# Vector-engine waits in the per-level score merge of the HGRN2 intra-chunk attention

A Trainium2 kernel in raw Bass, reviewed for correctness before it was run.

## The reference

~~~python
import jax, jax.numpy as jnp
from jax import lax
import numpy as np
D_MODEL = 1024
BATCH = 1
SEQ = 1024
DEPTH = 2
CHUNK = 64
N_A_LAYERS = DEPTH // 2
N_B_LAYERS = DEPTH - N_A_LAYERS
HG_HEADS = 8
HG_EXPAND = 128
HG_F_DIM = HG_HEADS * HG_EXPAND
HG_V_DIM = D_MODEL
HG_HEAD_V = HG_V_DIM // HG_HEADS
HG_IN_DIM = 2 * HG_F_DIM + 2 * HG_V_DIM
SW_Q_HEADS = 16
SW_KV_HEADS = 4
SW_HEAD_DIM = D_MODEL // SW_Q_HEADS
SW_GROUP = SW_Q_HEADS // SW_KV_HEADS
SW_KV_DIM = SW_KV_HEADS * SW_HEAD_DIM
WINDOW = 128
WINDOW_CHUNKS = WINDOW // CHUNK
D_FF = 4 * D_MODEL
EPS = 1e-6
kernel_name = "hgrn2_yoco_swa_sink_hybrid"
def _rmsnorm(x, gain):
    xf = x.astype(jnp.float32)
    y = xf * lax.rsqrt(jnp.mean(xf * xf, axis=-1, keepdims=True) + EPS)
    return (y * gain.astype(jnp.float32)).astype(x.dtype)
def _modulate(h, shift, scale):
    return h * (1 + scale[:, None, :]) + shift[:, None, :]
def _hgrn2_chunk_scan(q, k, v, log_f):
    B, T, H, DK = q.shape
    DV = v.shape[-1]
    nc = T // CHUNK
    def to_chunks(a):
        return a.reshape(B, nc, CHUNK, H, a.shape[-1]).transpose(1, 0, 3, 2, 4)
    qc, kc, vc, gc = to_chunks(q), to_chunks(k), to_chunks(v), to_chunks(log_f)
    causal = jnp.tril(jnp.ones((CHUNK, CHUNK), dtype=bool))
    def step(S, inp):
        q_, k_, v_, g_ = inp
        b = jnp.cumsum(g_, axis=2)
        o_inter = jnp.einsum('bhtk,bhkv->bhtv', q_ * jnp.exp(b), S)
        diff = b[:, :, :, None, :] - b[:, :, None, :, :]
        decay = jnp.exp(jnp.where(causal[:, :, None], diff, -jnp.inf))
        scores = jnp.einsum('bhtk,bhsk,bhtsk->bhts', q_, k_, decay)
        o_intra = jnp.einsum('bhts,bhsv->bhtv', scores, v_)
        b_last = b[:, :, -1, :]
        S = jnp.exp(b_last)[..., None] * S + jnp.einsum(
            'bhsk,bhsv->bhkv', k_ * jnp.exp(b_last[:, :, None, :] - b), v_)
        return S, o_inter + o_intra
    S0 = jnp.zeros((B, H, DK, DV), jnp.float32)
    _, o = lax.scan(step, S0, (qc, kc, vc, gc))
    return o.transpose(1, 0, 3, 2, 4).reshape(B, T, H, DV)
def _hgrn2_mixer(h, w_in, w_out, g_norm, lb):
    B, T, _ = h.shape
    proj = h @ w_in
    zq, zf, zi, zg = jnp.split(proj, [HG_F_DIM, 2 * HG_F_DIM, 2 * HG_F_DIM + HG_V_DIM], axis=-1)
    zf = zf.astype(jnp.float32)
    lb = lb.astype(jnp.float32)
    log_f = jnp.logaddexp(jnp.log(lb), jnp.log1p(-lb) + jax.nn.log_sigmoid(zf))
    k = (1.0 - lb) * jax.nn.sigmoid(-zf)
    q = jax.nn.silu(zq.astype(jnp.float32))
    heads = lambda a: a.reshape(B, T, HG_HEADS, -1)
    o = _hgrn2_chunk_scan(heads(q), heads(k), heads(zi.astype(jnp.float32)), heads(log_f))
    o = o * lax.rsqrt(jnp.mean(o * o, axis=-1, keepdims=True) + EPS) * g_norm.astype(jnp.float32)
    o = o * jax.nn.silu(heads(zg.astype(jnp.float32)))
    return o.reshape(B, T, HG_V_DIM).astype(h.dtype) @ w_out
def _band(a, nc):
    pad = jnp.pad(a, ((0, 0), (WINDOW_CHUNKS - 1, 0), (0, 0), (0, 0), (0, 0)))
    return jnp.concatenate([pad[:, j:j + nc] for j in range(WINDOW_CHUNKS)], axis=2)
def _shared_kv(x, c_act, kv_ada_w, kv_ada_b, kv_norm, kv_w, kv_b):
    B, T, _ = x.shape
    nc = T // CHUNK
    shift, scale = jnp.split(c_act @ kv_ada_w + kv_ada_b, 2, axis=-1)
    h = _modulate(_rmsnorm(x, kv_norm), shift, scale)
    k, v = jnp.split(h @ kv_w + kv_b, 2, axis=-1)
    shp = (B, nc, CHUNK, SW_KV_HEADS, SW_HEAD_DIM)
    return _band(k.reshape(shp), nc), _band(v.reshape(shp), nc)
def _swa_sink_mixer(h, k_band, v_band, w_q, b_q, w_o, sinks):
    B, T, _ = h.shape
    nc = T // CHUNK
    q = (h @ w_q + b_q).reshape(B, nc, CHUNK, SW_KV_HEADS, SW_GROUP, SW_HEAD_DIM)
    s = jnp.einsum('bnqhgd,bnkhd->bhgnqk', q, k_band).astype(jnp.float32) * (SW_HEAD_DIM ** -0.5)
    key_chunk = jnp.arange(nc)[:, None] - (WINDOW_CHUNKS - 1) + jnp.arange(WINDOW_CHUNKS)[None, :]
    valid = jnp.repeat(key_chunk >= 0, CHUNK, axis=1)
    s = jnp.where(valid[:, None, :], s, -jnp.inf)
    sink = jnp.broadcast_to(
        sinks.astype(jnp.float32).reshape(1, SW_KV_HEADS, SW_GROUP, 1, 1, 1), s.shape[:-1] + (1,))
    p = jax.nn.softmax(jnp.concatenate([s, sink], axis=-1), axis=-1)[..., :-1]
    o = jnp.einsum('bhgnqk,bnkhd->bnqhgd', p.astype(v_band.dtype), v_band).reshape(B, T, D_MODEL)
    return o @ w_o
def setup_inputs(seed: int = 0) -> dict:
    key = jax.random.key(seed)
    ks = jax.random.split(key, 24)
    n = lambda k, shape, s: jax.random.normal(k, shape, jnp.float32) * s
    D = D_MODEL
    return {
        "x": n(ks[0], (BATCH, SEQ, D), 1.0),
        "c": n(ks[1], (BATCH, D), 1.0),
        "ada_w": n(ks[2], (DEPTH, D, 6 * D), 0.5 * D ** -0.5),
        "ada_b": n(ks[3], (DEPTH, 6 * D), 0.02),
        "norm_mix": 1.0 + n(ks[4], (DEPTH, D), 0.02),
        "norm_mlp": 1.0 + n(ks[5], (DEPTH, D), 0.02),
        "mlp_w1": n(ks[6], (DEPTH, D, D_FF), D ** -0.5),
        "mlp_w2": n(ks[7], (DEPTH, D_FF, D), D_FF ** -0.5),
        "hg_w_in": n(ks[8], (N_A_LAYERS, D, HG_IN_DIM), D ** -0.5),
        "hg_w_out": n(ks[9], (N_A_LAYERS, HG_V_DIM, D), HG_V_DIM ** -0.5),
        "hg_g_norm": 1.0 + n(ks[10], (N_A_LAYERS, HG_HEAD_V), 0.02),
        "hg_lb_gamma": n(ks[11], (N_A_LAYERS, HG_F_DIM), 1.0),
        "kv_ada_w": n(ks[12], (D, 2 * D), 0.5 * D ** -0.5),
        "kv_ada_b": n(ks[13], (2 * D,), 0.02),
        "kv_norm": 1.0 + n(ks[14], (D,), 0.02),
        "kv_w": n(ks[15], (D, 2 * SW_KV_DIM), D ** -0.5),
        "kv_b": n(ks[16], (2 * SW_KV_DIM,), 0.02),
        "sw_w_q": n(ks[17], (N_B_LAYERS, D, SW_Q_HEADS * SW_HEAD_DIM), D ** -0.5),
        "sw_b_q": n(ks[18], (N_B_LAYERS, SW_Q_HEADS * SW_HEAD_DIM), 0.02),
        "sw_w_o": n(ks[19], (N_B_LAYERS, SW_Q_HEADS * SW_HEAD_DIM, D), (SW_Q_HEADS * SW_HEAD_DIM) ** -0.5),
        "sw_sinks": n(ks[20], (N_B_LAYERS, SW_Q_HEADS), 1.0),
        "final_norm": 1.0 + n(ks[21], (D,), 0.02),
    }
def reference(x, c, ada_w, ada_b, norm_mix, norm_mlp, mlp_w1, mlp_w2, hg_w_in, hg_w_out,
              hg_g_norm, hg_lb_gamma, kv_ada_w, kv_ada_b, kv_norm, kv_w, kv_b,
              sw_w_q, sw_b_q, sw_w_o, sw_sinks, final_norm):
    c_act = jax.nn.silu(c)
    lb_cum = jnp.cumsum(jax.nn.softmax(hg_lb_gamma.astype(jnp.float32), axis=0), axis=0)
    lbs = jnp.maximum(lb_cum - lb_cum[0:1], 0.0)
    k_band = v_band = None
    for l in range(DEPTH):
        sh1, sc1, g1, sh2, sc2, g2 = jnp.split(c_act @ ada_w[l] + ada_b[l], 6, axis=-1)
        h = _modulate(_rmsnorm(x, norm_mix[l]), sh1, sc1)
        if l < N_A_LAYERS:
            y = _hgrn2_mixer(h, hg_w_in[l], hg_w_out[l], hg_g_norm[l], lbs[l])
        else:
            b = l - N_A_LAYERS
            y = _swa_sink_mixer(h, k_band, v_band, sw_w_q[b], sw_b_q[b], sw_w_o[b], sw_sinks[b])
        x = x + g1[:, None, :] * y
        h = _modulate(_rmsnorm(x, norm_mlp[l]), sh2, sc2)
        x = x + g2[:, None, :] * (jnp.square(jax.nn.relu(h @ mlp_w1[l])) @ mlp_w2[l])
        if l == N_A_LAYERS - 1:
            k_band, v_band = _shared_kv(x, c_act, kv_ada_w, kv_ada_b, kv_norm, kv_w, kv_b)
    return _rmsnorm(x, final_norm)
_drawn_inputs = setup_inputs
def setup_inputs(seed=0):
    import zlib
    import numpy as np
    out = dict(_drawn_inputs(seed))
    spreads = {}
    factors = {'norm_mix': 8.0,
     'norm_mlp': 4.596,
     'hg_g_norm': 8.0,
     'kv_ada_b': 8.0,
     'kv_norm': 8.0,
     'kv_b': 64.0,
     'sw_b_q': 22.281,
     'sw_sinks': 8.0,
     'final_norm': 7.791}
    for name, (base, spread) in spreads.items():
        noise = np.random.default_rng([zlib.crc32(name.encode()), seed]).standard_normal(out[name].shape)
        drawn = base * np.exp(spread * noise) if base else spread * noise
        out[name] = __import__('jax').numpy.asarray(drawn.astype(out[name].dtype))
    for name, factor in factors.items():
        out[name] = (out[name] * factor).astype(out[name].dtype)
    return out
~~~

## The kernel before

This version passed the check below.

Parts that the change does not touch are left out, as marked.

~~~python
import concourse.bass as bass
from concourse import mybir
from contextlib import ExitStack
P = 128
T = 1024
D = 1024
KT = D // P
HALF = 512
NHALF = T // HALF
HEADS = 8
NCH = T // P
LEVELS = 7
DEPTH = 2
D_FF = 4096
GROUP = 2
NGROUPS = D_FF // P // GROUP
KV_TILES = 2
QCH = 64
EPS = 1e-6
UNIT = 1024
ADA_N = 256
ADA_KH = 4
ADA_CHUNKS = (6 * D * DEPTH + 2 * D) // ADA_N
ADA_FIRST = 2 * D // ADA_N
SCORE_SCALE = 64 ** -0.5
U_HGRN = HEADS * 4 + HEADS
U_MLP = 2 * D_FF // P
U_ATT = 4 + 8 + 8
N_UNITS = U_HGRN + DEPTH * U_MLP + U_ATT
COLS = {}
# ... lines 31 to 36 left out
N_COLS = _at
SH1, SC1, G1, SH2, SC2, G2, KSH, KSC, SH1B, SC1B, G1B, SH2B, SC2B, G2B = (8 * i for i in range(14))
HG_PAIR = dict(unit=10, tile=16, set0=8, set1=8, aux=10, head=2, ada=8, red=2, rs=2)
MLP_TWO = dict(unit=8, tile=20, set0=10, set1=10, hid=4)
MLP_TWO_ADA = dict(MLP_TWO, aux=2, ada=8, red=2)
def ada_count(n):
    return n("ada", ADA_FIRST * KT, ADA_KH)
class Counts:
    def __init__(self):
        self.n = dict.fromkeys(("unit", "tile", "set0", "set1", "aux", "head", "ada", "red",
                                "rs", "hid", "sqadd", "xn", "h", "norm"), 0)
        self.i, self.per, self.start = None, {}, None
# ... lines 49 to 62 left out
def build(nc, xT, weights, ada, cols, ident_in, masks_in, outT):
    f32, f32r, u8 = mybir.dt.float32, mybir.dt.float32r, mybir.dt.uint8
    ALU, ACT, AX = mybir.AluOpType, mybir.ActivationFunctionType, mybir.AxisListType
    ctx = ExitStack()
    with ctx:
        def sb(name, shape, dt=f32):
            return ctx.enter_context(nc.sbuf_tensor(name, shape, dt))
        def sem(name):
            return ctx.enter_context(nc.semaphore(name))
# ... lines 72 to 119 left out
        acc = [ctx.enter_context(nc.psum_tensor(f"acc{s}", [P, T], f32)) for s in range(2)]
        lev = ctx.enter_context(nc.psum_tensor("lev", [P, T], f32))
        aux = ctx.enter_context(nc.psum_tensor("aux", [P, T], f32))
# ... lines 123 to 142 left out
        q_sig, g_sig = sem("q_sig"), sem("g_sig")
        lev_ready, lev_copied, merged = sem("lev_ready"), sem("lev_copied"), sem("merged")
        state_done, a_zero = sem("state_done"), sem("a_zero")
        osq_done, osq_summed = sem("osq_done"), sem("osq_summed")
# ... lines 147 to 160 left out
        FP_AT = {1: None}
# ... lines 162 to 167 left out
        MLP_LOOP = (NGROUPS - 2) // 2
# ... lines 169 to 216 left out
        def _(eng):
# ... lines 218 to 299 left out
            def part_hi():
                e = (n.n["head"] + 1) % 2
                eng.wait_ge(aux_free, n("aux"))
                eng.activation(o_hi[:, e, :], g_b, ACT.Copy).then_inc(ohi_done, 1)
            def slot_i():
                split_hi()
                load_ada()
                take(n.n["tile"] % 2)
                ge(eng, osq_summed, n("head"))
                eng.activation(vt_b, acc_now(), ACT.Copy).then_inc(acc_free[set_now()], 1)
                n.add("ada")
                n.add("unit")
            def slot_g():
# ... lines 313 to 317 left out
                take(n.n["tile"] % 2)
                ge(eng, o_split, n("head"))
                eng.activation(g_b, acc_now(), ACT.Sigmoid).then_inc(g_sig, 1)
                n.add("ada")
                n.add("unit")
                n.add("head")
            def slot_m(tiles, last=False):
                if not last:
# ... lines 326 to 479 left out
        def _(eng):
# ... lines 481 to 547 left out
            def scores(j):
                if j == 0:
                    eng.wait_ge(acc_free[1], n("set1"))
                    eng.wait_ge(gates_done, n("head", 2, 2))
                    ge(eng, lev_copied, n("head", 0, 8))
                    for c in range(NCH):
                        ins = eng.matmul(lev[:, c * P:(c + 1) * P], k_b[:, c * P:(c + 1) * P],
                                         q_b[:, c * P:(c + 1) * P], start=True, stop=True)
                else:
                    L = 2 ** (j - 1)
                    bank = (j - 1) % 2
                    eng.wait_ge(merged, n("head", j, 8))
                    eng.wait_ge(lev_copied, n("head", max(1, j - 1), 8))
                    for c in range(NCH):
                        right = halves(q_b[:, c * P:(c + 1) * P], L)[:, :, 1, :]
                        at = bank * HALF + c * 64
                        ins = eng.matmul(lev[:, at:at + 64].rearrange("p (b l) -> p b l", l=L),
                                         k_b[:, c * P:(c + 1) * P], right, start=True, stop=True)
                ins.then_inc(lev_ready, 1)
            def turn_8(src, m=NCH, first=0):
                aux_take()
# ... lines 569 to 575 left out
            def turn_k():
                eng.wait_ge(merged, n("head", 0, 8))
                turn_8(k_b)
            def updates():
# ... lines 580 to 584 left out
            def head_out():
                eng.wait_ge(lev_copied, n("head", 0, 8))
                aux_take()
                for c in range(NCH):
# ... lines 589 to 602 left out
            def pair(first):
                for e in range(2):
# ... lines 605 to 610 left out
                    if e == 0 and not first:
                        out_pair(n("head"))
                    unit(h_hi_k, h_lo_k, 1, None,
                         {0: lambda: scores(3), 1: turn_v, 2: lambda: scores(4),
                          4: lambda: scores(5), 6: lambda: scores(6), 7: lambda: scores(7)})
                    n.add("head")
                    n.add("ada", 4)
            pair(True)
# ... lines 619 to 681 left out
                if b:
                    eng.wait_ge(p_exp, b)
                for a in range(2):
                    for c in range(2):
                        n0 = 2 * m + c
                        key = QCH * max(n0 - 1, 0)
                        for gp in range(2):
                            at = a * HALF + c * 256 + gp * P
                            ins = eng.matmul(lev[:, at:at + P],
                                             qT[64 * a:64 * a + 64, p, n0, 2 * gp:2 * gp + 2, :]
                                             .rearrange("p g q -> p (g q)"),
                                             kT[64 * a:64 * a + 64, p, key:key + P],
                                             start=True, stop=True)
                ins.then_inc(s_ready, 1)
            def att_turn(b):
                eng.wait_ge(p_done, b + 1)
                if b == 0:
                    eng.wait_ge(aux_free, v_turned)
                else:
                    eng.wait_ge(att_done, b)
                for j in range(8):
                    ins = eng.transpose(aux[:, j * P:(j + 1) * P], p_b[:, j * P:(j + 1) * P], ident[:, :])
                ins.then_inc(t_ready, 1)
            def att_out(b):
                p, m = b // 8, b % 8
                eng.wait_ge(pt_done, b + 1)
                for a in range(2):
                    for c in range(2):
                        v = v_al[:, m, :] if c or not m else v_sh[:, m - 1, :]
                        hd = (2 * p + a) * 64
                        ins = eng.matmul(aux[64 * a:64 * a + 64, c * 256:(c + 1) * 256],
                                         v[:, hd:hd + 64],
                                         pt_b[:, a * HALF + c * 256:a * HALF + (c + 1) * 256],
                                         start=True, stop=True)
                ins.then_inc(o_ready, 1)
            def two_batches(b):
                def nxt(b):
                    if b + 1 not in (8, 16):
                        att_scores(b + 1)
                return {0: (lambda: att_scores(b)) if b % 8 == 0 else (lambda: None),
                        2: lambda: att_turn(b), 3: lambda: (att_out(b), nxt(b)),
                        6: lambda: att_turn(b + 1), 7: lambda: (att_out(b + 1), nxt(b + 1))}
            for j in range(4):
                unit(h_hi_k, h_lo_k, 1, None, two_batches(2 * j))
            def o_ready_k(p):
                def ready(d, k):
                    if d == 0:
                        eng.wait_ge(h_ready, n("h", 4 * p + k + 1))
                return ready
            for p in range(2):
                for j in range(4):
                    unit(lambda k: h_hi[:, 4 * p + k, :], lambda k: h_lo[:, 4 * p + k, :], 2,
                         o_ready_k(p), two_batches(8 + 2 * j) if p == 0 else None)
            n.add("h", KT)
            norm()
            n.add("h", KT)
            mlp(False)
            norm()
        @block.vector
        def _(eng):
            n = Counts()
            def split_lo(ahead=1):
                s = (n.n["unit"] + ahead) % 2
                eng.wait_ge(hi_split, n("unit", ahead + 1))
                eng.tensor_tensor(w_lo[:, s, :], raw[:, s, :], w_hi[:, s, :].bitcast(f32), ALU.subtract)\
                   .then_inc(lo_split, 1)
            def take():
                eng.wait_ge(acc_ready, n("tile", 1))
                s = n.n["tile"] % 2
                n.add("tile")
                n.add(f"set{s}")
                return s
            def ada_unit():
                i = n.n["ada"] % 4
                s, g = n.n["ada"] % 2, n.n["ada"] // 4 % 2
                eng.wait_ge(ada_in[s], n("ada", 8 * (2 - s), 8))
                dst = ada_acc[:, g, (i // 2) * ADA_N:(i // 2 + 1) * ADA_N]
                for k in range(ADA_KH):
                    kk = (i % 2) * ADA_KH + k
                    src = ada_raw[:, s, k * ADA_N:(k + 1) * ADA_N]
                    cv = cact[:, kk:kk + 1]
                    if kk == 0:
                        ins = eng.tensor_scalar(dst, src, cv, None, ALU.mult)
                    else:
                        eng.wait_ge(ada_step, ada_steps(k))
                        ins = eng.scalar_tensor_tensor(out=dst, in0=src, scalar=cv, in1=dst,
                                                       op0=ALU.mult, op1=ALU.add)
                    ins.then_inc(ada_step, 1)
                n.add("ada")
            def ada_steps(k):
                return n("ada", ADA_FIRST * KT + k, ADA_KH)
            def mod_cols(at):
                ins = eng.tensor_tensor(modv[:, bass.ds(n("red", 16, 4), 4)], aux[:, at:at + 4],
                                        vecs[:, bass.ds(n("red", 16 + COLS["adab"], 4), 4)], ALU.add)
                n.add("red")
                return ins
            def stream(gate_at, d):
                s = take()
                eng.scalar_tensor_tensor(out=x[:, d, :], in0=acc[s][:, :],
                                         scalar=modv[:, gate_at + d:gate_at + d + 1], in1=x[:, d, :],
                                         op0=ALU.mult, op1=ALU.add)\
                   .then_inc(acc_free[s], 1)
            def norm():
                for k in range(1, KT):
                    eng.wait_ge(sq_done, n("sqadd", k + 1))
                    if k == 1:
                        eng.tensor_tensor(acc_b, sq_b[0], sq_b[1], ALU.add)\
                           .then_inc(sq_added, 2)
                    else:
                        eng.wait_ge(sq_added, n("sqadd", k))
                        eng.tensor_tensor(acc_b, acc_b, sq_b[k % 2], ALU.add).then_inc(sq_added, 1)
                n.add("sqadd", KT)
                n.add("aux")
                s = n.n["rs"] % 2
                eng.wait_ge(aux_ready, n("aux"))
                eng.tensor_scalar(ms[:, s, :], aux[:, 0:8], 1.0 / D, EPS, ALU.mult, ALU.add)\
                   .then_inc(ms_ready, 1)
                eng.wait_ge(rstd_ready, n("rs", 1))
                n.add("rs")
                eng.tensor_tensor(diag_b.rearrange("p (c t) -> p c t", t=P),
                                  ident[:, :].rearrange("p (o t) -> p o t", o=1).broadcast_to([P, NCH, P]),
                                  rstd[:, s, :].rearrange("p (c o) -> p c o", o=1).broadcast_to([P, NCH, P]),
                                  ALU.mult).then_inc(aux_free, 1)
                n.add("aux")
            def rb_ready():
                eng.wait_ge(aux_free, n("aux"))
            def gains(row, name, scale_at):
                eng.tensor_scalar(small[:, 4 + row, :], modv[:, scale_at:scale_at + 8], 1.0, None, ALU.add)\
                   .then_inc(gain_done, 1)
                eng.wait_ge(gain_done, 2 * row + 1)
                eng.tensor_tensor(gain[:, row, :], small[:, 4 + row, :], col(name, 0, 8), ALU.mult)\
                   .then_inc(gain_done, 1)
            def apply():
                for k in range(KT + 1):
                    if k < KT:
                        if k >= 2:
                            eng.wait_ge(hf_done, n("xn", k - 1))
                        eng.tensor_tensor(xn_b[k % 2], x[:, k, :], rb_b, ALU.mult).then_inc(xn_done, 1)
                    if k:
                        j = k - 1
                        eng.wait_ge(hhi_done, n("h", j + 1))
                        eng.tensor_tensor(h_lo[:, j, :], hf_b[j % 2], h_hi[:, j, :].bitcast(f32),
                                          ALU.subtract).then_inc(h_ready, 1)
                n.add("h", KT)
                n.add("xn", KT)
            eng.wait_ge(const_in, 48)
            eng.wait_ge(c_sig, 1)
            eng.tensor_tensor(cact[:, :], col("c", 0, 8), small[:, 0, :], ALU.mult).then_inc(c_act_done, 1)
            eng.tensor_tensor(small[:, 1, :], col("gamma", 0, 8), col("gamma", 0, 8), ALU.subtract)\
               .then_inc(lb_step, 1)
            eng.wait_ge(lb_exp, 1)
            eng.reciprocal(small[:, 3, :], small[:, 2, :]).then_inc(lb_step, 1)
            eng.wait_ge(lb_step, 2)
            eng.tensor_tensor(small[:, 3, :], small[:, 3, :], small[:, 2, :], ALU.mult).then_inc(lb_step, 1)
            eng.wait_ge(lb_step, 3)
            eng.tensor_tensor(lb[:, :], small[:, 3, :], small[:, 3, :], ALU.subtract).then_inc(lb_step, 1)
            eng.wait_ge(lb_step, 4)
            eng.tensor_scalar(lb[:, :], lb[:, :], 0.0, None, ALU.max).then_inc(lb_step, 1)
            eng.wait_ge(lb_step, 5)
            eng.tensor_scalar(omlb[:, :], lb[:, :], -1.0, 1.0, ALU.mult, ALU.add).then_inc(lb_step, 1)
            split_lo(0)
            eng.wait_ge(c_act_done, 1)
            for j in range(ADA_FIRST):
                eng.wait_ge(pro_in[j % 4], 16 * (j // 4 + 1))
                dst = pro_acc[:, j * ADA_N:(j + 1) * ADA_N]
                for k in range(KT):
                    src = pro_b[j % 4][:, k * ADA_N:(k + 1) * ADA_N]
                    if k == 0:
                        ins = eng.tensor_scalar(dst, src, cact[:, 0:1], None, ALU.mult)
                    else:
                        eng.wait_ge(ada_step, j * KT + k)
                        ins = eng.scalar_tensor_tensor(out=dst, in0=src, scalar=cact[:, k:k + 1],
                                                       in1=dst, op0=ALU.mult, op1=ALU.add)
                    ins.then_inc(ada_step, 1)
            norm()
            rb_ready()
            n.add("aux")
            eng.wait_ge(aux_ready, n("aux"))
            eng.tensor_tensor(modv[:, 0:16], aux[:, 0:16], col("adab", 0, 16), ALU.add)\
               .then_inc(aux_free, 1)
            eng.wait_ge(aux_free, n("aux"))
            gains(0, "mix0", SC1)
            apply()
            eng.memset(a_b, 0.0).then_inc(a_zero, 1)
            def merge(j):
                if j == 1:
                    eng.wait_ge(lev_ready, n("head", 1, 8))
                    eng.tensor_tensor(q_b, q_b, f_b, ALU.mult).then_inc(merged, 1)
                    return
                L = 2 ** (j - 2)
                eng.wait_ge(lev_ready, n("head", j, 8))
                eng.wait_ge(merged, n("head", j - 1, 8))
                fl = fprod(L).rearrange("p (b two) -> p b two", two=2)
                even, odd = fl[:, :, 0:1], fl[:, :, 1:2]
                nb = T // (2 * L)
                eng.tensor_tensor(fprod(2 * L).rearrange("p (b o) -> p b o", o=1), even, odd, ALU.mult)
                qr, kl = halves(q_b, L)[:, :, 1, :], halves(k_b, L)[:, :, 0, :]
                eng.tensor_tensor(qr, qr, even.broadcast_to([P, nb, L]), ALU.mult)
                eng.tensor_tensor(kl, kl, odd.broadcast_to([P, nb, L]), ALU.mult).then_inc(merged, 1)
            def keep(j):
                eng.wait_ge(lev_ready, n("head", j + 1, 8))
                if j == 0:
                    eng.copy_predicated(a_b, masks[:, LEVELS * HALF:], lev[:, :]).then_inc(lev_copied, 1)
                    return
                L = 2 ** (j - 1)
                eng.wait_ge(lev_copied, n("head", j, 8))
                bank = (j - 1) % 2
                eng.copy_predicated(
                    halves(a_b, L)[:, :, 1, :],
                    masks[:, (j - 1) * HALF:j * HALF].rearrange("p (b l) -> p b l", l=L),
                    lev[:, bank * HALF:(bank + 1) * HALF].rearrange("p (b l) -> p b l", l=L))\
                   .then_inc(lev_copied, 1)
            def states():
                n.add("aux")
                eng.wait_ge(aux_ready, n("aux"))
                mod_cols(T - 4).then_inc(mod_done, 1)
                decay = fprod(P)
                eng.tensor_copy(s_b[:, 0:P], aux[:, 0:P]).then_inc(state_done, 1)
                last = NCH - 2
                for c in range(1, last + 1):
                    eng.wait_ge(state_done, n("head", c - last, last))
                    eng.scalar_tensor_tensor(out=s_b[:, c * P:(c + 1) * P],
                                                   in0=s_b[:, (c - 1) * P:c * P],
                                                   scalar=decay[:, c:c + 1],
                                                   in1=aux[:, c * P:(c + 1) * P],
                                                   op0=ALU.mult, op1=ALU.add)\
                       .then_inc(aux_free if c == last else state_done, 1)
            def norm_out():
                n.add("aux")
                s = n.n["rs"] % 2
                eng.wait_ge(osq_done, n("head"))
                eng.tensor_reduce(small[:, 15, :], osq_b.rearrange("p (c v) -> p c v", v=P), AX.X, ALU.add)\
                   .then_inc(osq_summed, 1)
                eng.wait_ge(osq_summed, n("head"))
                eng.tensor_scalar(ms[:, s, :], small[:, 15, :], 1.0 / P, EPS, ALU.mult, ALU.add)\
                   .then_inc(ms_ready, 1)
                eng.wait_ge(rstd_ready, n("rs", 1))
                n.add("rs")
                eng.tensor_tensor(on_b.rearrange("p (c v) -> p c v", v=P),
                                  aux[:, :].rearrange("p (c v) -> p c v", v=P),
                                  rstd[:, s, :].rearrange("p (c o) -> p c o", o=1).broadcast_to([P, NCH, P]),
                                  ALU.mult).then_inc(aux_free, 1)
            def gate_out():
                n.add("aux")
                eng.wait_ge(acc_free[1], n("set1"))
                eng.wait_ge(aux_ready, n("aux"))
                eng.scalar_tensor_tensor(out=g_b, in0=aux[:, :], scalar=col("gnorm"), in1=g_b,
                                         op0=ALU.mult, op1=ALU.mult)\
                   .then_inc(aux_free, 1)
            def part_lo():
                e = (n.n["head"] + 1) % 2
                eng.wait_ge(ohi_done, n("head"))
                eng.tensor_tensor(o_lo[:, e, :], g_b, o_hi[:, e, :].bitcast(f32), ALU.subtract)\
                   .then_inc(o_split, 1)
            def slot_f(tail):
                split_lo()
                ada_unit()
                if tail:
                    n.add("aux")
                    states()
                s = take()
                hd = n("head")
                eng.wait_ge(f_raw, n("head", 1))
                eng.tensor_scalar(f_b, f_b, omlb[:, bass.ds(hd, 1)], lb[:, bass.ds(hd, 1)],
                                  ALU.mult, ALU.add).then_inc(gates_done, 1)
                eng.wait_ge(acc_free[s], n(f"set{s}"))
                eng.tensor_scalar(k_b, k_b, omlb[:, bass.ds(hd, 1)], None, ALU.mult)\
                   .then_inc(gates_done, 1)
                n.add("unit")
            def slot_q(tail):
                split_lo()
                ada_unit()
                if tail:
                    norm_out()
                    gate_out()
                s = take()
                eng.wait_ge(q_sig, n("head", 1))
                eng.tensor_tensor(q_b, q_b, acc[s][:, :], ALU.mult)\
                   .then_inc(acc_free[s], 1)
                if tail:
                    part_lo()
                n.add("unit")
            def slot_i(first_a):
                split_lo()
                ada_unit()
                if first_a:
                    eng.wait_ge(a_zero, 1)
                eng.wait_ge(gates_done, n("head", 2, 2))
                eng.wait_ge(acc_free[1], n("set1"))
                for j in range(3):
                    merge(j + 1)
                    keep(j)
                take()
                n.add("unit")
            def slot_g():
                split_lo()
                ada_unit()
                n.add("aux")
                for j in range(3, 8):
                    merge(j + 1)
                    keep(j)
                s = take()
                eng.wait_ge(g_sig, n("head", 1))
                eng.tensor_tensor(g_b, g_b, acc[s][:, :], ALU.mult)\
                   .then_inc(acc_free[s], 1)
                n.add("unit")
                n.add("head")
            def pair(first):
                for e in range(2):
                    tail = not (first and e == 0)
                    slot_f(tail)
                    slot_q(tail)
                    slot_i(first and e == 0)
                    if e == 0 and not first:
                        for un in range(2):
                            split_lo()
                            for d in range(4):
                                stream(G1, 4 * un + d)
                            n.add("unit")
                    slot_g()
            pair(True)
            with eng.Fori(0, 3) as i:
                n.enter(i, HG_PAIR)
                pair(False)
                n.leave(3)
            n.add("aux")
            states()
            norm_out()
            gate_out()
            part_lo()
            for un in range(2):
                split_lo()
                for d in range(4):
                    stream(G1, 4 * un + d)
                n.add("unit")
            def mlp(ada_too, gate_at, unit_follows):
                def first(g):
                    for _ in range(GROUP):
                        split_lo()
                        if ada_too:
                            ada_unit()
                        take()
                        j = n.n["hid"] % 2
                        eng.wait_ge(hidhi_done, n("hid", 1))
                        par = n.n["hid"] // 2 % 2
                        eng.tensor_tensor(hid_lo[:, par, j, :], relu_b[j],
                                          hid_hi[:, par, j, :].bitcast(f32), ALU.subtract)\
                           .then_inc(hid_done, 1)
                        n.add("hid")
                        n.add("unit")
                def second(g, sums):
                    for un in range(2):
                        if g < NGROUPS - 1 or un == 0 or unit_follows:
                            split_lo()
                        if ada_too:
                            ada_unit()
                        for d in range(4):
                            stream(gate_at, 4 * un + d)
                            if sums and un == 0 and d == 0:
                                group_cols()
                        n.add("unit")
                def group_cols():
                    n.add("aux")
                    eng.wait_ge(aux_ready, n("aux"))
                    mod_cols(0).then_inc(aux_free, 1)
                first(0)
                first(1)
                second(0, ada_too)
                with eng.Fori(0, MLP_LOOP) as i:
                    n.enter(i, MLP_TWO_ADA if ada_too else MLP_TWO)
                    for g in (1, 2):
                        first(g + 1)
                        second(g, ada_too)
                    n.leave(MLP_LOOP)
                second(NGROUPS - 1, False)
                if ada_too:
                    group_cols()
            eng.wait_ge(mod_done, HEADS)
            gains(1, "mlp0", SC2)
            norm()
            rb_ready()
            apply()
            mlp(True, G2, True)
            eng.wait_ge(aux_free, n("aux"))
            gains(2, "kvn", KSC)
            gains(3, "mix1", SC1B)
            norm()
            rb_ready()
            apply()
            for j in range(4):
                split_lo()
                take()
                n.add("unit")
            n.add("aux", 4)
            apply()
            def blocks(buf):
                return buf.rearrange("p (j n) -> p j n", n=P)
            def maxima(b):
                eng.wait_ge(s_ready, b + 1)
                if b % 8 == 0:
                    for a in range(2):
                        for c in range(2):
                            j = 4 * a + 2 * c
                            w = P if c else QCH
                            ins = eng.tensor_reduce(smx[:, 0, j:j + 2],
                                                    blocks(lev[:, :])[:, j:j + 2, 0:w], AX.X, ALU.max)
# ... lines 1088 to 1158 left out
def kernel(**inputs):
# ... lines 1160 to 1221 left out
    for j in range(1, LEVELS + 1):
        L = 2 ** (j - 1)
        right = query[0] // L % 2 == 1
        pairs = (key // (2 * L) == query // (2 * L)) & (key // L % 2 == 0)
        masks[:, (j - 1) * HALF:j * HALF] = np.tile(pairs[:, right], (1, NCH))
    masks[:, LEVELS * HALF:] = np.tile(key == query, (1, NCH))
# ... lines 1228 to 1233 left out
    aps = [nc.dram_tensor("in_" + k, v.shape, mybir.dt.from_np(v.dtype), kind="ExternalInput").ap()
           for k, v in arrays.items()]
    out = nc.dram_tensor("outT", (KT, P, T), f32, kind="ExternalOutput").ap()
# ... lines 1237 to 1240 left out
~~~

## The change

Each head builds its intra-chunk score matrix `a_b` from eight PSUM score passes in `lev`, one diagonal pass and seven doubling levels, each copied in under a mask by `keep(j)`. The change trims the semaphore waits at the head of `keep`. `merge(j + 1)` runs on the same engine just before it and already waits for the score pass, and the copies are issued in level order on one in-order queue. Fewer waits should shorten the vector stream in `slot_i` and `slot_g`.

~~~diff
--- before.py
+++ after.py
@@ -878,14 +878,12 @@
                 qr, kl = halves(q_b, L)[:, :, 1, :], halves(k_b, L)[:, :, 0, :]
                 eng.tensor_tensor(qr, qr, even.broadcast_to([P, nb, L]), ALU.mult)
                 eng.tensor_tensor(kl, kl, odd.broadcast_to([P, nb, L]), ALU.mult).then_inc(merged, 1)
             def keep(j):
-                eng.wait_ge(lev_ready, n("head", j + 1, 8))
                 if j == 0:
                     eng.copy_predicated(a_b, masks[:, LEVELS * HALF:], lev[:, :]).then_inc(lev_copied, 1)
                     return
                 L = 2 ** (j - 1)
-                eng.wait_ge(lev_copied, n("head", j, 8))
                 bank = (j - 1) % 2
                 eng.copy_predicated(
                     halves(a_b, L)[:, :, 1, :],
                     masks[:, (j - 1) * HALF:j * HALF].rearrange("p (b l) -> p b l", l=L),
~~~

## The check

The check is the build for the chip, then a run in the instruction-level simulator with its race detector on. The run must end, and the outputs must be finite and agree with the reference within bounds. The ways it can end:

A. it passes
B. a data race: two accesses to the same memory (SBUF, PSUM or DRAM) that nothing orders, a PSUM bank conflict among them
C. a semaphore race: a wait that different increments can meet, or an increment or clear that is not ordered with a wait and can change what the wait sees
D. deadlock or hang: instructions wait on each other for ever, whether the build finds the cycle, the simulator stops, or the run times out
E. NaN or inf turns up in an output or on the way
F. wrong values: finite, but they differ from the reference by more than the check allows
G. a read of memory that was never written or still holds another tile's data, or an access out of bounds
H. the build refuses the kernel: no space, an operand or instruction that the hardware rules do not allow, or a check of the builder such as low-precision accumulation
I. the chip stops the program with an error

## The review, before the run

Two waits leave `keep(j)`, and they need separate arguments.

**`lev_ready`, PE writes `lev`, DVE reads it.** Every call site is `merge(j + 1)` followed by `keep(j)`. `merge(1)` waits `n("head", 1, 8)`, and `merge(j)` for larger j waits `n("head", j, 8)`. So `merge(j + 1)` has already waited for exactly the value `keep(j)` asked for, 8·head + j + 1. This holds for j = 0 to 7, so the removed line was a duplicate. Safe.

**PE overwriting `lev` while DVE reads it.** `scores(j)` still waits `lev_copied` at 8·head + max(1, j−1). Level j uses bank (j−1)%2, last read by `keep(j-2)`, which brings the count to j−1. For j = 1 and 2 the wait covers `keep(0)`, which reads both banks. Safe and unchanged.

**Counts.** `keep` still increments `lev_copied` once per call, eight per head, all from the vector engine in order. No wait loses its increment, so there is no new deadlock and no semaphore ambiguity.

**Head boundary.** `scores(0)` waits `lev_copied` at `n("head", 0, 8)`, so the next head's `keep(0)` follows the last `keep(7)` through `lev_ready`. Safe.

**`lev_copied`, DVE against DVE on `a_b`.** This is the place that deserves the least trust. Successive `copy_predicated` calls write overlapping parts of `a_b` and must preserve what the mask leaves out. `keep(1)` (L=1) addresses the odd columns and `keep(2)` (L=2) addresses columns 2 and 3 of every four, so column 3 of each four is shared. The masks choose different partitions, but the access patterns overlap.

What could still order `keep(1)` before `keep(2)`, for head 0:
- `keep(1)` raises `lev_copied` to 2.
- `merge(3)` waits `lev_ready` ≥ 3 and `merged` ≥ 2.
- `lev_ready` = 3 comes from `scores(2)`, which waited `merged` ≥ 2 and `lev_copied` ≥ 1. That proves `keep(0)` finished, not `keep(1)`.
- `merged` = 2 comes from `merge(2)`, issued before `keep(1)`.
- The three operations of `merge(3)` sit in between, but nothing waits for their increment before `keep(2)`.

No wait reaches the completion of `keep(1)`. The general gap is that `lev_ready` = j+1 proves only `keep(j-2)`:
- `keep(1)` after `keep(0)`: ordered, since `scores(1)` waits `lev_copied` ≥ 1.
- `keep(3)` after `keep(2)`: ordered, because `ada_unit` in `slot_g` waits `ada_step` for an operation issued after `keep(2)`.
- `keep(2)`, `keep(4)`, `keep(5)`, `keep(6)`, `keep(7)`: each unordered against its predecessor.

**Does program order on one engine suffice?** The Trainium skill's VectorE page says that DRAIN does not make a same-engine read-after-write safe and that a semaphore is the general remedy. It also reports that one intervening DVE operation removed the stale read it measured, so silicon may well be right here.

The code treats same-engine dependencies as needing semaphores: `ada_step` between accumulation steps, `sq_added` between adds into `acc_b`, `state_done` between states, and `gain_done` in `gains`. A detector that follows semaphore order would report `keep(1)` against `keep(2)` in the first `slot_i`.

**Other failures.** Shapes, masks, dtypes and allocation are untouched, so a build refusal or an uninitialised read is unlikely. If the simulator applies vector instructions in order, the values stay right. The remaining doubt is whether the detector accepts in-order writes on one engine.

Chances: A 17%, B 77%, C 2%, D 1%, E 0.5%, F 1.5%, G 0.5%, H 0.3%, I 0.2%.

Forecast: B

## The result

The version failed with a data race.

~~~text
RaceCondition: Single-core race (core 0)
WRITE(zone) without proper synchronization with prior op WRITE(zone) which is DVE instruction #125, but this WRITE is only synchronized with DVE instructions through #124.
Prior Instruction I-6909 : DVE CopyPredicated out=[dt.float32@zone_set+6145:[[16384, 128], [2, 512]]] in=[dt.uint8@masks_set:[[4608, 128], [1, 512]], dt.float32@lev_set:[[1024, 128], [1, 512]]]  update:S[lev_copied]++1
Current Instruction I-6915 : DVE CopyPredicated out=[dt.float32@zone_set+6146:[[16384, 128], [4, 256], [1, 2]]] in=[dt.uint8@masks_set+512:[[4608, 128], [1, 512]], dt.float32@lev_set+512:[[1024, 128], [1, 512]]]  update:S[lev_copied]++1
~~~

## The repair

A later version passed the same check. Against the failing version:

~~~diff
--- before.py
+++ after.py
@@ -865,18 +865,19 @@
             eng.memset(a_b, 0.0).then_inc(a_zero, 1)
             def merge(j):
                 if j == 1:
                     eng.wait_ge(lev_ready, n("head", 1, 8))
                     eng.tensor_tensor(q_b, q_b, f_b, ALU.mult).then_inc(merged, 1)
                     return
                 L = 2 ** (j - 2)
                 eng.wait_ge(lev_ready, n("head", j, 8))
                 eng.wait_ge(merged, n("head", j - 1, 8))
+                eng.wait_ge(lev_copied, n("head", j - 1, 8))
                 fl = fprod(L).rearrange("p (b two) -> p b two", two=2)
                 even, odd = fl[:, :, 0:1], fl[:, :, 1:2]
                 nb = T // (2 * L)
                 eng.tensor_tensor(fprod(2 * L).rearrange("p (b o) -> p b o", o=1), even, odd, ALU.mult)
                 qr, kl = halves(q_b, L)[:, :, 1, :], halves(k_b, L)[:, :, 0, :]
                 eng.tensor_tensor(qr, qr, even.broadcast_to([P, nb, L]), ALU.mult)
                 eng.tensor_tensor(kl, kl, odd.broadcast_to([P, nb, L]), ALU.mult).then_inc(merged, 1)
             def keep(j):
                 if j == 0:
~~~

## Why

The fault is the removal of `eng.wait_ge(lev_copied, n("head", j, 8))` from `keep(j)`. It was the only direct wait from one `copy_predicated` into `a_b` to the next.

**Which instructions the message names.** The prior write starts at +6145 with step 2, reads `masks_set` at offset 0 and `lev_set` at 0. That is `keep(1)`: L = 1, odd columns, bank 0. The current write starts at +6146 with steps [4,256],[1,2] and reads both sources at +512. That is `keep(2)`: L = 2, bank 1. Column 3 of every four lies in both patterns.

**Which trip.** Count the vector operations, not the waits:
- constants, 7; `split_lo(0)`, 1; the `ADA_FIRST` loop, 8·8 = 64
- `norm`, 9; the `modv` add, 1; `gains`, 2; `apply`, 16; the memset, 1. Running total 101
- `slot_f(False)`, 7, to 108; `slot_q(False)`, 6, to 114
- `slot_i`: `split_lo` and `ada_unit`, 5, to 119; `merge(1)` is 120; `keep(0)` is 121; `merge(2)` is 122 to 124; `keep(1)` is 125

So #125 is `keep(1)` of the first head, and #124 is the last operation of `merge(2)`. From I-6909 to I-6915 there is room for the two waits and three operations of `merge(3)`, then `keep(2)`.

**Why only through #124.** Before `keep(2)`, `merge(3)` waits `merged` ≥ 2, which #124 raises. It also waits `lev_ready` ≥ 3 from `scores(2)`, which had waited `merged` ≥ 2 and `lev_copied` ≥ `max(1, j - 1)` = 1. That value means `keep(0)`, #121. `keep(1)` raises `lev_copied` to 2, and nothing ahead of `keep(2)` waits for 2.

By the same reasoning `keep(4)` to `keep(7)` each lack an order after their predecessor. `keep(1)` is ordered after `keep(0)` through `scores(1)`. `keep(3)` is ordered after `keep(2)` through the `ada_step` waits in `slot_g`. The run stopped at the first report, so the later levels are not run.

**The repair.** The added line in `merge(j)` is `eng.wait_ge(lev_copied, n("head", j - 1, 8))`. `merge(j + 1)` precedes `keep(j)` at every call, so it waits for 8·head + j, exactly the value the deleted line waited for. For `keep(2)`, `merge(3)` now waits `lev_copied` ≥ 2, which is `keep(1)`'s own increment. `merge(1)` returns early without the new wait. `keep(0)` needs none, because `scores(0)` already waits `lev_copied` at `n("head", 0, 8)`.

This is a true order on completion, not a way round the check. It cannot deadlock, since the awaited `keep` is issued earlier on the same queue. It stands before the products of `merge` rather than after them, so it holds those products back as well; the cost of that is not run.

**What has nothing to do with it.** The other deleted line, `eng.wait_ge(lev_ready, n("head", j + 1, 8))`, was a duplicate of the wait in `merge(j + 1)`. The repaired version leaves it out and passes. Reads of `lev` against the PE's next passes were guarded by `scores` throughout.

The evidence does not show whether the failing version would have produced wrong values, since the race detector ended the run.

## On a chip

Harm is doubtful and not run on a chip. The Trainium skill's VectorE page says program order alone does not make a same-engine read-after-write safe, but that one intervening DVE operation removed the stale reads it measured, and here three operations of `merge` lie between successive copies. The level masks also select disjoint elements of `a_b`, so harm would need `copy_predicated` to rewrite unselected elements from stale data, and nothing shown says whether it does.

## The review in hindsight

The review was right in both cause and letter. The deciding step was to ask of each remaining wait which instruction it proves finished, instead of trusting the one in-order queue: "That proves `keep(0)` finished, not `keep(1)`", followed by "`merged` = 2 comes from `merge(2)`, issued before `keep(1)`". Those two sentences are the tool's "only synchronized with DVE instructions through #124" in words.

It also named the overlapping column 3, the exact pair `keep(1)` against `keep(2)` and the first `slot_i`. It treated the two deleted waits separately and cleared `lev_ready` as a duplicate, which the repair bears out.

The 17% left to A rested on doubt about whether the detector accepts in-order writes on one engine. The kernel's own `ada_step`, `sq_added` and `state_done` waits, which the review cited, were already evidence that it does not, though each of them guards an operation that reads the earlier result.

## What to carry to other kernels

When a wait is removed as redundant, write down the value it waited for and find another wait, or an explicit drain, that proves the same instruction finished on every path; one removed line may be a duplicate and its neighbour the only order. In raw code, issue order on the vector engine did not count as synchronisation for this race detector, even for two writes with other operations between them. Judge overlap by the access patterns: predicated copies whose masks are disjoint were still reported as overlapping writes. A wait relayed through another engine reaches no later into the first engine's work than the increments that the relaying engine waited for, which may be one step too old.
